# A change to a kernel

A Trainium2 kernel in raw Bass. Each change is traced through the code before it is run; then its result is given, and at the end why.

## The inputs

From the reference program:

~~~python
D_MODEL = 1024
BATCH = 1
SEQ = 256
DEPTH = 1
PLE_DIM = 256
D_POOL = 512
POOL_WINDOWS = (2, 4, 8, 16)
N_POOL_GROUPS = len(POOL_WINDOWS)
POOL_GROUP = D_POOL // N_POOL_GROUPS
D_ATTN = D_MODEL - D_POOL
N_HEADS = 8
HEAD_DIM = D_ATTN // N_HEADS
MOBA_BLOCK = 256
MOBA_TOPK = 3
Q_CHUNK = 32
NUM_BUCKETS = 32
MAX_DISTANCE = 128
D_FF = 2816
CONV_WIDTH = 3
EPS = 1e-6
D_IN = D_POOL + 3 * D_ATTN
DEPTH_2 = 2
CONV_WIDTH_2 = 512
CONV_K = 3
SWA_HEADS = 8
SWA_KV_HEADS = 2
SWA_HEAD_DIM = 64
WINDOW = 128
SWA_BLOCK = 128
GLA_HEADS = 4
GLA_DK = 64
GLA_DV = 128
GLA_GATE_RANK = 16
GLA_GATE_TAU = 16.0
GLA_CHUNK = 64
MLA_HEADS = 4
MLA_Q_RANK = 256
MLA_KV_RANK = 128
MLA_NOPE = 64
MLA_ROPE = 32
MLA_V = 128
MLA_BLOCK = 128
ROPE_THETA = 10000.0
D_FF_2 = ((-(-8 * D_MODEL // 3) + 255) // 256) * 256
ALPHA = (2.0 * DEPTH_2) ** 0.25
BETA = (8.0 * DEPTH_2) ** -0.25
LN_EPS = 1e-5
RMS_EPS = 1e-6
N_EVEN = (DEPTH_2 + 1) // 2
N_ODD = DEPTH_2 // 2
EVEN_IN = sum(EVEN_SPLITS)
def setup_inputs(seed=0):
    out = dict(first_inputs(seed))
    for name, value in second_inputs(seed + 1).items():
        if name != "x":
            out[name + "_2"] = value
    return out
def setup_inputs(seed=0):
    import zlib
    import numpy as np
    out = dict(_drawn_inputs(seed))
    spreads = {}
    factors = {'conv_b': 3.52,
     'ev_sinks_2': 8.0,
     'od_gla_w_gate_2': 3.902,
     'od_gla_b_gate_2': 8.0,
     'od_gla_norm_g_2': 8.0,
     'od_mla_q_norm_g_2': 8.0,
     'od_mla_kv_norm_g_2': 8.0}
    for name, (base, spread) in spreads.items():
        noise = np.random.default_rng([zlib.crc32(name.encode()), seed]).standard_normal(out[name].shape)
        drawn = base * np.exp(spread * noise) if base else spread * noise
        out[name] = __import__('jax').numpy.asarray(drawn.astype(out[name].dtype))
    for name, factor in factors.items():
        out[name] = (out[name] * factor).astype(out[name].dtype)
    return out
~~~

## The kernel

This version passes the check below. Parts that the changes do not touch are left out, as marked.

~~~python
from contextlib import ExitStack
import math
import numpy as np
import concourse.bass as bass
from concourse import mybir
F32 = mybir.dt.float32
F32R = mybir.dt.float32r
U8 = mybir.dt.uint8
ALU = mybir.AluOpType
ACT = mybir.ActivationFunctionType
AX_X = mybir.AxisListType.X
P = 128
SEQ = 256
D = 1024
NCH = D // P
# ... lines 16 to 20 left out
RMS_EPS, LN_EPS = 1e-6, 1e-5
BUCKETS, MAX_DISTANCE = 32, 128
# ... lines 23 to 39 left out
def centred(u):
# ... lines 41 to 68 left out
class Chain:
    def __init__(self, eng, sem):
        self.eng, self.sem, self.count = eng, sem, Cursor()
    def done(self, ins):
        self.count.n += 1
        return ins.then_inc(self.sem, 1)
    def settle(self):
        self.eng.wait_ge(self.sem, self.count.at())
def build(nc, d, out):
    with ExitStack() as ctx:
        def sb(name, shape, dt=F32):
            return ctx.enter_context(nc.sbuf_tensor(name, shape, dt))
# ... lines 81 to 94 left out
        sq = sb("sq", [P, NCH, SEQ])
        proj = sb("proj", [P, 16, SEQ])
        vtok = sb("vtok", [P, 2, 512])
        rinv = sb("rinv", [P, 512])
        tok_var = sb("tok_var", [P, 8])
        tok_rinv = sb("tok_rinv", [P, 8])
        tok_ffn = sb("tok_ffn", [P, 2])
        row_sq = sb("row_sq", [P, 4])
        row_var = sb("row_var", [P, 2])
# ... lines 104 to 109 stand in the diff
        row_mean = sb("row_mean", [P, SLOTS])
        shift_col = sb("shift_col", [P, 4])
# ... lines 112 to 115 left out
        mean_w = sb("mean_w", [P, 3, P])
# ... lines 117 to 125 left out
        ps = ctx.enter_context(nc.psum_tensor("ps", [P, 8, 512], F32))
# ... lines 127 to 146 left out
        gained = sq[:, :, :].rearrange("p a b -> p (a b)").rearrange("p (t n) -> p t n", t=2)
        result = y[:, :, :].rearrange("p a b -> p (a b)").rearrange("p (t n) -> p t n", t=2)
        wide = bias[:, :, :].rearrange("p a b -> p (a b)")
# ... lines 150 to 153 left out
        y_tok = y[:, :, :].rearrange("p a b -> p (a b)").rearrange("p (t n) -> p t n", t=2)
        gla_o = proj[:, 12:16, :].rearrange("p (a c) t -> p a (c t)", a=2)
# ... lines 156 to 162 stand in the diff
            level_done level_kept v_copied gla_out gla_sq gla_copied gla_normed gr_done
            mla_sq mla_normed rinv_ready mla_hi mla_split rope_done mla_evac
            shift_hi x_own x_scaled x_normed x_summed x_mean x_mean_copied x_centred vop_hi vop_lo
            act_step dve_step result_ready acc_done rinv_copied out_stored""".split()
        S = {n: sem(n) for n in names}
# ... lines 168 to 174 stand in the diff
        def chunk(b, c):
            return ps[:, b, c * SEQ:c * SEQ + SEQ]
        def acc(c):
            return chunk(c // 2, c % 2)
        def pair(t, i):
            return t[:, 2 * i:2 * i + 2, :]
# ... lines 181 to 199 left out
        def _(sp):
            sp.dma_start(vec[:], d["vec"]).then_inc(S["vec_loaded"], 16)
            sp.dma_start(pair(x, 0), pair(d["x"], 0)).then_inc(x_loaded[0], 16)
            sp.dma_start(raw[:, 0, :], d["stream"][0]).then_inc(raw_loaded[0], 16)
            for i in range(1, 4):
                sp.dma_start(pair(x, i), pair(d["x"], i)).then_inc(x_loaded[i], 16)
# ... lines 206 to 227 left out
        def _(pool):
            own = Chain(pool, S["x_own"])
            def chained(ins):
                own.done(ins)
                own.settle()
            def inverse_root(i):
                n = STATISTICS[i]
                pool.wait_ge(S["var_ready"], i + 1)
                m = pool.tensor_tensor(tok_rinv[:, 0:n], tok_var[:, 0:n], minus_half[:, 0:n], ALU.pow)
                m.then_inc(S["tok_rinv_ready"], 1)
# ... lines 238 to 241 left out
                                       ).then_inc(S["row_root_ready"], 1)
            pool.memset(mean_w[:, 0, :], 1.0 / D).then_inc(S["pool_const"], 1)
# ... lines 244 to 249 stand in the diff
            inverse_root(0)
            pool.wait_ge(S["table_copied"], 1)
            pool.dma_start(scratch.ap().rearrange("h (a b) -> h a b", a=2), table).then_inc(S["table_stored"], 16)
            pool.wait_ge(S["table_stored"], 16)
            pool.dma_start(bias[:, :, P:384], bass.AP(scratch, 0, [[1, P], [384, HEADS], [1, SEQ]])
                           ).then_inc(S["bias_loaded"], 16)
            pool.dma_start(bias[:, :, 0:P], bass.AP(scratch, P, [[1, P], [384, HEADS], [1, P]])
                           ).then_inc(S["bias_loaded"], 16)
            pool.wait_ge(S["late_loaded"], 16 * len(late_consts))
            pool.tensor_copy(gmask[:], gmask_f).then_inc(S["pool_const"], 1)
# ... lines 260 to 262 left out
            def sum_x(j=None):
# ... lines 264 to 267 left out
                pool.tensor_tensor(x_sum[:, 0, :], x_sum[:, 0, :], x_sum[:, 1, :], ALU.add).then_inc(S["x_summed"], 1)
# ... lines 269 to 273 left out
            def normed_x(gain, shift, layer, scaled, j):
                pool.wait_ge(S["rinv_copied"], scaled)
                for i in range(4):
                    chunk_passed(j + 2 + i)
                    own.done(pool.tensor_tensor(pair(sq, i), pair(y, i), over(rinv[:, 0:SEQ], 2), ALU.mult))
                own.settle()
                for c in range(NCH):
                    chunk_passed(j + 6 + c)
                    pool.tensor_scalar(x[:, c, :], sq[:, c, :], vcol(gain, layer * 8 + c),
                                       vcol(shift, layer * 8 + c), ALU.mult, ALU.add).then_inc(S["x_normed"], 1)
                norms[0] += 1
                pool.wait_ge(S["x_normed"], 8 * norms[0])
# ... lines 286 to 307 stand in the diff
        @block.tensor
        def _(pe):
# ... lines 310 to 320 left out
            def first_chunks(o, p, operand, hi=op_hi, lo=op_lo):
                slots = (unit.n % SLOTS, (unit.n + 1) % SLOTS)
                for part in (((0,), (1,)) if operand == 0 else ((0, 1),)):
                    pe.wait_ge(S["split_done"], unit.at(part[-1] + 1))
                    for k in range(NCH):
                        if k % 2 == 0:
                            pe.wait_ge(S["norm_hi"], 4 * operand + k // 2 + 1)
# ... lines 328 to 332 left out
                for k in range(NCH):
                    if k % 2 == 0:
                        pe.wait_ge(S["operand_ready"], 4 * operand + k // 2 + 1)
# ... lines 336 to 340 left out
            def out_chunk(o, hi=op_hi, lo=op_lo, half=None):
                s = take()
                for k in range(NCH) if half is None else range(4 * half, 4 * half + 4):
                    w = slice(k * P, k * P + P)
                    m = three(o, w_hi[:, s, w], w_lo[:, s, w], hi[:, k, :], lo[:, k, :], k == 0, k == NCH - 1)
                if half != 0:
                    given(m)
            def row_chunk(xh, xl, first, last, half=None):
                s = take()
                for t in range(2) if half is None else (half,):
                    a, b = xh[:, t * P:t * P + P], xl[:, t * P:t * P + P]
                    for f in range(2):
# ... lines 353 to 355 left out
                        m = pe.matmul(bank(2 * t + f), b, w_hi[:, s, n], start=False, stop=last,
                                      skip_group_check=True)
# ... lines 358 to 386 left out
            def in_chunk(xh, xl, first, last, by_bank=True, half=None, base=0):
                s = take()
                for c in range(NCH) if half is None else range(4 * half, 4 * half + 4):
                    w = slice(c * P, c * P + P)
                    m = three(chunk(base + c // 2, c % 2), w_hi[:, s, w], w_lo[:, s, w], xh, xl, first and c % 2 == 0, last,
                              skip_group_check=True)
# ... lines 393 to 408 left out
            def mean_of_x(o):
# ... lines 410 to 412 left out
                pe.matmul(o, mean_w[:, 0, :], x_sum[:, 0, :], start=True, stop=True).then_inc(S["x_mean"], 1)
# ... lines 414 to 417 left out
            def token_means(b, cols):
                parts = [(col, w, src) for col, w, chunks in cols for src in chunks]
                for i, (col, w, src) in enumerate(parts):
                    src = src() if callable(src) else src
                    for t in range(2):
                        m = pe.matmul(ps[:, b, col + t:col + t + 1], src[:, t * P:t * P + P], mean_w[:, w, 0:1],
# ... lines 424 to 435 stand in the diff
                pe.wait_ge(S["tok_rinv_ready"], spreads[0])
                for i, (col, b, at) in enumerate(places):
# ... lines 438 to 444 stand in the diff
                        pe.wait_ge(S["x_centred"], 12 + c // 2 + 1)
                    for t in range(2):
                        pe.matmul(ps[:, 2 * t + c // 4, c % 4 * P:c % 4 * P + P], x[:, c, t * P:t * P + P], alpha_ident[:],
                                  start=False, stop=False, skip_group_check=True)
            def feed_forward(operand, free, scaled, shifted=True, final=False):
                hi, lo, n = (op_hi_wide, op_lo_wide, SEQ + 2) if shifted else (op_hi, op_lo, SEQ)
                def up(c):
                    out_chunk(bank(4 + 2 * c, 0, n), hi, lo)
                    out_chunk(bank(5 + 2 * c, 0, n), hi, lo)
                def down(c, j, first=False, last=False):
                    pe.wait_ge(S["h_ready"], j)
# ... lines 456 to 465 stand in the diff
                down(0, j + 1, first=True)
# ... lines 467 to 514 left out
            def pair_values(g, v):
# ... lines 516 to 521 left out
                for e in range(2):
                    m = pe.matmul(ps[rows[e], 7, 384:512], v(e, 1), t[:, e, SEQ:384], start=False, stop=True,
                                  skip_group_check=True)
# ... lines 525 to 528 left out
            def mix_filler(c, mixed, half=None):
                pe.wait_ge(S["mix_ready"], mixed)
                in_chunk(mix_hi[:, c, :], mix_lo[:, c, :], c == 0, c == 7, half=half)
            for c in range(12):
                if c >= 4:
                    pe.wait_ge(S["evac"], EV_IN + c - 3)
                if c == 0:
                    first_chunks(chunk(0, 0), chunk(1, 0), 0)
                elif c > 1:
                    out_chunk(chunk(c % 4, 0))
# ... lines 539 to 549 stand in the diff
                pair_values(p, lambda e, t: vtok[:, t, p * P + e * 64:p * P + e * 64 + 64])
            for i in range(4):
                if i == 3:
                    pe.wait_ge(S["evac"], EV_IN + 12)
                    moba_scores(0)
                token_unit(512, op_hi, op_lo, 2 * i, 2, i == 3, banks=(6, 7))
                if i == 1:
                    pe.wait_ge(S["late_loaded"], 16 * len(late_consts))
                    pe.wait_ge(S["pooled"], 1)
                    pe.wait_ge(S["evac"], EV_IN + 10)
# ... lines 560 to 564 left out
            pe.wait_ge(S["evac"], EV_IN + 14)
# ... lines 566 to 590 left out
            pe.wait_ge(S["x_ready"], 8)
# ... lines 592 to 598 left out
            for c in range(18):
                if c >= 4:
                    pe.wait_ge(S["evac"], EV_EVEN + c - 3)
# ... lines 602 to 614 left out
            pe.wait_ge(S["evac"], EV_EVEN + 17)
            swa_scores(0)
            pe.wait_ge(S["evac"], EV_EVEN + 18)
# ... lines 618 to 624 left out
            pe.wait_ge(S["evac"], EV_EVEN + 19)
# ... lines 626 to 656 left out
            def diagonal():
                pe.wait_ge(S["evac"], EV_ODD + 5)
# ... lines 659 to 680 left out
            raw_operand = (op_hi_wide, op_lo_wide)
            for c in range(10):
                if c >= 3:
                    pe.wait_ge(S["evac"], EV_ODD + c - 2)
                if c == 0:
                    pe.wait_ge(S["z_ready"], 8)
# ... lines 687 to 695 stand in the diff
                    m.then_inc(S["gate_z"], 1)
                if c > 2:
                    out_chunk(bank(c % 3, 0, SEQ + 2), *raw_operand)
# ... lines 699 to 707 left out
            pe.wait_ge(S["evac"], EV_ODD + 9)
# ... lines 709 to 718 left out
            pe.wait_ge(S["evac"], EV_ODD + 10)
# ... lines 720 to 762 left out
            def mla_values(p):
# ... lines 764 to 766 left out
                for e in range(2):
                    h = 2 * p + e
                    pe.matmul(bank(4 + e, 0, SEQ), mv[:, 0, h * P:h * P + P], t[:, e, 0:SEQ], start=True, stop=False,
                              skip_group_check=True)
                    m = pe.matmul(bank(4 + e, P, P), mv[:, 1, h * P:h * P + P], t[:, e, SEQ:384], start=False, stop=True,
                                  skip_group_check=True)
# ... lines 773 to 800 left out
        def _(act):
# ... lines 802 to 817 left out
            def step(ahead=True):
                if ahead:
                    split_hi()
                unit.n += 1
# ... lines 822 to 827 left out
                else:
                    unit_done()
# ... lines 830 to 835 stand in the diff
                    act.activation(pair(sq, b), bank2(b), ACT.Square, scale=D ** -0.5, accum_out=row_sq[:, b:b + 1]
                                   ).then_inc(S["row_sq_ready"], 1)
# ... lines 838 to 841 left out
            def operand_piece(dst, src, ready, i):
                act.wait_ge(S[ready], seen[ready] + i + 1)
                act.activation(pair(dst, i), pair(src, i), ACT.Copy).then_inc(S["norm_hi"], 1)
            def operand_hi(src, ready, gain=None):
                for i in range(4):
                    if gain is None:
                        operand_piece(mix_hi, src, ready, i)
                    else:
                        act.wait_ge(S[ready], seen[ready] + i + 1)
                        for c in (2 * i, 2 * i + 1):
                            m = act.activation(op_hi[:, c, :], src[:, c, :], ACT.Copy, scale=vcol(gain, c))
                        m.then_inc(S["norm_hi"], 1)
# ... lines 854 to 859 stand in the diff
                accs[0] += 3
                act.wait_ge(S["units_done"], unit.at(-2))
                act.activation(op_hi_wide[:, :, SEQ:], vcol(shift, layer * 8, 8).unsqueeze(2).to_broadcast([P, NCH, 2]),
                               ACT.Copy).then_inc(S["shift_hi"], 1)
                for i in range(4):
                    act.wait_ge(S["z_ready"], ln[0] * 4 + i + 1)
                    for c in (2 * i, 2 * i + 1):
                        m = act.activation(op_hi[:, c, :], y[:, c, :], ACT.Copy, scale=vcol(gain, layer * 8 + c))
# ... lines 868 to 873 stand in the diff
                act.wait_ge(S["x_mean"], n)
                act.activation(x_mean_sb, chunk(b, 0), ACT.Copy).then_inc(S["x_mean_copied"], 1)
            def copy_out(dst, src, func=ACT.Copy, scale=1.0):
                act.activation(dst, src, func, scale=scale).then_inc(S["evac"], 1)
            def pair_exp(g, sink):
# ... lines 879 to 882 left out
                for b, cols in enumerate((slice(0, P), slice(P, 384))):
                    for e in range(2):
                        i = 2 * b + e
                        m = act.activation(pair_logit[:, r, e, cols], pair_logit[:, r, e, cols], ACT.Exp,
                                           bias=pair_stat[:, r, i:i + 1], accum_out=pair_stat[:, r, 4 + i:5 + i])
# ... lines 888 to 911 left out
            def feed_forward(convolve, late=0, mean=0):
                j0 = hidden.n
# ... lines 914 to 919 stand in the diff
                    else:
                        m = act.activation(gate[:, c, :], gate_n[:, c, :], ACT.Silu, bias=shift_col[:, c:c + 1])
# ... lines 922 to 952 left out
            act.wait_ge(S["pool_const"], 1)
            own.done(act.activation(first[:], mean_w[:, 0, 0:1], ACT.Copy))
            act.wait_ge(S["vec_loaded"], 16)
            for i in range(4):
# ... lines 957 to 959 left out
                m.then_inc(S["norm_hi"], 1)
                if i == 0:
                    split_hi()
            for _ in range(3):
# ... lines 964 to 971 stand in the diff
            v_units = unit.n
            def moba_values_ready():
                act.wait_ge(S["units_done"], v_units)
                for t in range(2):
                    copy_out(vtok[:, t, :], bank(6 + t), scale=tok_rinv[:, t:t + 1])
            pair_attention(0, moba_values_ready)
            row_squares()
            scaled_row(0)
            operand_hi(x, "x_ready", gain="g_ffn_pre")
# ... lines 981 to 985 left out
            operand_hi(x, "x_ready")
            step()
            step()
            for c in range(NCH):
                step()
                unit_done()
                act.activation(sq[:, c, :], chunk(c % 4, 0), ACT.Sigmoid).then_inc(S["sig_done"], 1)
# ... lines 993 to 1010 left out
            def fade(i):
                act.wait_ge(S["span_done"], i)
                if i > 2:
                    act.wait_ge(S["faded"], i - 2)
# ... lines 1015 to 1020 stand in the diff
                    own.settle()
                    own.done(act.activation(soft, soft, ACT.Exp, scale=-1.0))
                    own.settle()
                    act.activation(soft, soft, ACT.Ln, bias=1.0).then_inc(S["softplus_done"], 1)
                if c == 4:
                    for i in range(4):
                        act.wait_ge(S["x_scaled"], i + 1)
                        for k in (2 * i, 2 * i + 1):
                            act.activation(x[:, k, :], sq[:, k, :], ACT.Identity, bias=vcol("ln_ffn_b", k),
# ... lines 1030 to 1036 left out
                if c == 7:
                    for i in range(4):
                        act.wait_ge(S["x_normed"], 8 + 2 * i + 2)
                        act.activation(pair(mix_hi, i), pair(x, i), ACT.Copy).then_inc(S["vop_hi"], 1)
                if c == 8:
                    act.wait_ge(S["evac"], EV_ODD + 8)
                    own.done(act.activation(sq[:, 4:6, :], proj[:, 0:2, :], ACT.Square))
                    act.activation(sq[:, 6, :], proj[:, 3, :], ACT.Square).then_inc(S["mla_sq"], 1)
# ... lines 1045 to 1063 left out
            act.wait_ge(S["evac"], EV_ODD + 10)
# ... lines 1065 to 1068 left out
            for a in range(2):
                act.activation(pair(sq, a), bank2(2 + a), ACT.Square).then_inc(S["gla_sq"], 1)
# ... lines 1071 to 1073 left out
            for i in range(2):
                step()
                unit_done()
                act.activation(proj[:, 10 + i, :], chunk(7 - i, 0), ACT.Silu).then_inc(S["gr_done"], 1)
# ... lines 1078 to 1105 left out
        def _(dve):
            own = Chain(dve, S["dve_step"])
            unit, split, stats, hidden, head_count, ln = (Cursor() for _ in range(6))
# ... lines 1109 to 1119 left out
            def step(ahead=True):
                if ahead:
                    split_lo()
                unit.n += 1
            def unit_done():
                dve.wait_ge(S["units_done"], unit.at())
            def chained(ins):
                own.done(ins)
                own.settle()
# ... lines 1129 to 1134 left out
            accs = [0]
            def sum_squares(half):
# ... lines 1137 to 1152 stand in the diff
            def lo_piece(i, src, hi=op_hi, lo=op_lo):
                hi_n[0] += 1
                dve.wait_ge(S["norm_hi"], hi_n[0])
                if callable(src):
                    for c in (2 * i, 2 * i + 1):
                        m = src(c)
                else:
                    m = dve.tensor_tensor(pair(lo, i), pair(src, i), fp(pair(hi, i)), ALU.subtract)
                m.then_inc(S["operand_ready"], 1)
            def post_norm(n, gain, eps, operand=None):
                def variance(t):
                    dve.wait_ge(S["row_sq_ready"], 4 * n + 2 * t + 2)
                    dve.tensor_scalar(row_var[:, t:t + 1], row_sq[:, 2 * t:2 * t + 1], row_sq[:, 2 * t + 1:2 * t + 2],
                                      eps(t), ALU.add, ALU.add).then_inc(S["row_var_ready"], 1)
# ... lines 1167 to 1176 left out
                for i in range(4):
# ... lines 1178 to 1180 left out
                    m.then_inc(S["x_ready"], 1)
# ... lines 1182 to 1192 left out
            def last_layer_norm(n):
                def piece(v, t, f):
                    return v[:, t, f * 512:f * 512 + 512]
                def variance(t):
                    dve.wait_ge(S["row_sq_ready"], 4 * n + 2 * t + 2)
                    dve.tensor_scalar(row_var[:, t:t + 1], row_sq[:, 2 * t:2 * t + 1], row_sq[:, 2 * t + 1:2 * t + 2],
                                      LN_EPS, ALU.add, ALU.add).then_inc(S["row_var_ready"], 1)
# ... lines 1200 to 1221 left out
            def layer_norm(gain, shift, layer):
# ... lines 1223 to 1229 left out
                for b in range(4):
                    acc_complete(b)
                    dve.scalar_tensor_tensor(pair(y, b), pair(x, b), ALPHA, bank2(b), ALU.mult, ALU.add
                                             ).then_inc(S["z_ready"], 1)
# ... lines 1234 to 1240 left out
            def put_mix(c, n, src, to_hi=mix_hi, to_lo=mix_lo):
                hi, lo = to_hi[:, c:c + n, :], to_lo[:, c:c + n, :]
                chained(dve.tensor_copy(hi, src))
                dve.tensor_tensor(lo, src, fp(hi), ALU.subtract).then_inc(S["mix_ready"], n)
# ... lines 1245 to 1285 left out
            def pair_mix(g, turned):
                dve.wait_ge(S["pair_summed"], g + 1)
                c = 4 + g % 4
                hi, lo = (v[:, c, :].rearrange("p (t k) -> p t k", t=2) for v in (mix_hi, mix_lo))
                src = ps[:, 6:8, 384:512][:, :, ::-1] if turned else ps[:, 6:8, 384:512]
                chained(dve.tensor_copy(hi, src))
                dve.tensor_tensor(lo, src, fp(hi), ALU.subtract).then_inc(S["mix_ready"], 1)
            def pair_attention(g, tile, turned, sink=False):
# ... lines 1294 to 1308 left out
                step()
# ... lines 1310 to 1319 stand in the diff
                dve.wait_ge(S["p_hi_done"], 1)
                dve.tensor_tensor(p_lo[:], pt[:], fp(p_hi[:]), ALU.subtract).then_inc(S["p_split"], 1)
            def feed_forward(convolve, late=0, deferred=False):
                j0 = hidden.n
                def wcol(at, j):
                    return vec[:, bass.ds(j + (VEC["conv_w"] + at), 1)] if not isinstance(j, int) else \
                        vec[:, j + VEC["conv_w"] + at:j + VEC["conv_w"] + at + 1]
# ... lines 1327 to 1337 stand in the diff
                                step(ahead=False)
                        else:
                            step(ahead=not (late and isinstance(j, int) and j == NFF - 1))
                        if part == 0:
                            unit_done()
                            g = gate_n[:, c, :]
                            if convolve:
                                chained(dve.tensor_tensor(g, chunk(4 + 2 * c, 0), rinv[:, 0:SEQ], ALU.mult))
                                chained(dve.tensor_scalar(conv[:, c, :], g, wcol(2 * NFF, j), wcol(3 * NFF, j),
# ... lines 1347 to 1349 left out
                                dve.scalar_tensor_tensor(conv[:, c, 2:], g[:, 0:SEQ - 2], wcol(0, j), conv[:, c, 2:],
                                                         ALU.mult, ALU.add).then_inc(S["conv_done"], 1)
# ... lines 1352 to 1356 left out
                    if convolve:
                        dve.wait_ge(S["gate_act"], j + (j0 + 1))
                        chained(dve.tensor_tensor(h_fp[:, c, :], gate[:, c, :], chunk(5 + 2 * c, 0), ALU.mult))
                    else:
                        chained(dve.tensor_tensor(conv[:, c, :], chunk(5 + 2 * c, 0), rinv[:, 0:SEQ], ALU.mult))
                        dve.wait_ge(S["gate_act"], j + (j0 + 1))
                        chained(dve.scalar_tensor_tensor(h_fp[:, c, :], conv[:, c, :], bank(5 + 2 * c, SEQ, 1),
                                                         gate[:, c, :], ALU.add, ALU.mult))
                    chained(dve.tensor_copy(h_hi[:, c, :], h_fp[:, c, :]))
                    dve.tensor_tensor(h_lo[:, c, :], h_fp[:, c, :], fp(h_hi[:, c, :]), ALU.subtract
# ... lines 1367 to 1375 stand in the diff
                    split_p()
                step()
# ... lines 1378 to 1380 left out
                turns, per = NFF // 2 - 3, 8 + 2 * convolve
# ... lines 1382 to 1399 left out
            for i in range(4):
                hi_n[0] += 1
                dve.wait_ge(S["norm_hi"], hi_n[0])
# ... lines 1403 to 1405 left out
                m.then_inc(S["operand_ready"], 1)
# ... lines 1407 to 1411 left out
            sum_squares(1)
# ... lines 1413 to 1424 stand in the diff
                                           (proj[:, c, :], chunk(c % 4, 0), rinv[:, 0:SEQ]))
                    dve.scalar_tensor_tensor(q_out[:, :, ::-1], q_in, DH ** -0.5, q_rinv, ALU.mult, ALU.mult
                                             ).then_inc(S["evac"], 1)
                elif c < 12:
                    unit_done()
                    dve.tensor_tensor(u_pad[:, c, 16:] if c < 4 else proj[:, c, :], chunk(c % 4, 0), rinv[:, 0:SEQ],
                                      ALU.mult).then_inc(S["evac"], 1)
                if c == 5:
                    dve.wait_ge(S["evac"], EV_IN + 4)
                    n = 16 + SEQ
                    chained(dve.tensor_tensor(pad_b[:, :, 1:n], u_pad[:, :, 1:n], u_pad[:, :, 0:n - 1], ALU.add))
                    chained(dve.tensor_tensor(pad_c[:, 1:4, 2:n], pad_b[:, 1:4, 2:n], pad_b[:, 1:4, 0:n - 2], ALU.add))
                if c == 6:
                    chained(dve.tensor_tensor(pad_b[:, 2:4, 4:n], pad_c[:, 2:4, 4:n], pad_c[:, 2:4, 0:n - 4], ALU.add))
                    chained(dve.tensor_tensor(pad_c[:, 3, 8:n], pad_b[:, 3, 8:n], pad_b[:, 3, 0:n - 8], ALU.add))
                if c == 7:
                    sums = [pad_b, pad_c, pad_b, pad_c]
                    for g in range(4):
                        own.done(dve.scalar_tensor_tensor(proj[:, g, :], sums[g][:, g, 16:], 0.5 ** (g + 1),
                                                          u_pad[:, g, 16:], ALU.mult, ALU.subtract))
                    own.settle()
# ... lines 1446 to 1450 left out
                if c == 14:
                    dve.wait_ge(S["pool_mixed"], 1)
                    for g in range(4):
                        src = chunk(g // 2, g % 2)
# ... lines 1455 to 1466 left out
            for c in range(NCH):
# ... lines 1468 to 1471 left out
                if c % 2:
                    m.then_inc(S["x_ready"], 1)
# ... lines 1474 to 1476 left out
            for c in range(18):
                step()
                if c == 12:
                    dve.wait_ge(S["evac"], EV_EVEN + 12)
# ... lines 1481 to 1531 left out
            turned_k = y[lo_q, 0:3, :]
# ... lines 1533 to 1543 stand in the diff
                    chained(dve.tensor_tensor(dst, chunk(b, 0), rinv[:, 0:SEQ], ALU.mult))
                    m = dve.tensor_scalar(dst, dst, bank(b, SEQ, 1), 0.125 if c in (1, 2) else 1.0, ALU.add, ALU.mult)
                    if c == 0:
                        chained(m)
                        m = dve.memset(proj[32:33, 2, :], 1.0)
                else:
                    own.done(dve.tensor_tensor(dst, chunk(b, 0), rinv[:, 0:SEQ], ALU.mult))
                    m = dve.tensor_copy(shift_col[:, c - 8:c - 7], bank(b, SEQ, 1))
                m.then_inc(S["evac"], 1)
# ... lines 1553 to 1570 left out
                if c == 8:
                    own.done(dve.tensor_tensor(turned_k[:, 0, :], proj[lo_q, 2, :], cos, ALU.mult))
                    chained(dve.tensor_tensor(turned_k[:, 1, :], proj[hi_q, 2, :], sin, ALU.mult))
                    chained(dve.tensor_tensor(turned_k[:, 2, :], turned_k[:, 0, :], turned_k[:, 1, :], ALU.add))
                    own.done(dve.tensor_copy(mk[lo_q, :, :], over(turned_k[:, 2, :], 4)))
            step()
            hand_statistic(1, RMS_EPS)
            faded_pair(6)
# ... lines 1579 to 1585 stand in the diff
                own.done(dve.scalar_tensor_tensor(y[:, j, :], proj[:, j, :], vcol("q_g", j), rinv[:, 0:SEQ],
                                                  ALU.mult, ALU.mult))
            dve.scalar_tensor_tensor(y[:, 2, :], proj[:, 3, :], vcol("kv_g", 0), rinv[:, SEQ:512],
# ... lines 1589 to 1609 left out
            own.settle()
            dve.tensor_tensor(mq[lo_q, :, :], mq[lo_q, :, :], turned, ALU.add).then_inc(S["rope_done"], 1)
            step()
            hand_statistic(4, RMS_EPS)
            step()
            def gla_gate(a):
                dve.wait_ge(S["gr_done"], 2 + 2 * a)
# ... lines 1617 to 1623 stand in the diff
                                         ).then_inc(S["gla_normed"], 1)
            dve.wait_ge(S["gla_normed"], 2)
# ... lines 1626 to 1705 left out
def constants():
# ... lines 1707 to 1709 left out
    half = BUCKETS // 2
# ... lines 1711 to 1766 left out
~~~

## The check

Each version is built for the chip and then run in the instruction-level simulator with its race detector on. The run must end, and the outputs must be finite and agree with the reference within bounds. A version can fail by a data race, a semaphore race, a deadlock, NaN or inf, wrong values, a read of memory that it has not written, or a refusal by the build. The simulator fills memory that was never written with NaN and refuses most reads of bytes that still belong to an earlier tile.

## Change 1, to the kernel above

~~~diff
--- before.py
+++ after.py
@@ -104,6 +104,8 @@
         row_root = sb("row_root", [P, 2])
         first = sb("first", [P, 1])
         minus_half = sb("minus_half", [P, 8])
+        eps_col = sb("eps_col", [P, 2])
+        root_warm = sb("root_warm", [P, 1])
         bias = sb("bias", [P, HEADS, 384])
         pair_stat = sb("pair_stat", [P, 2, 16])
         work = sb("work", [P, 17, SEQ])
@@ -156,7 +158,7 @@
         names = """vec_loaded consts_loaded late_loaded pool_const table_ready table_copied table_stored bias_loaded
             pair_scored pair_read pair_shift pair_exp pair_scaled pair_turned pair_copied pair_summed v_turned
             split_hi_done split_done units_done sq_ready sq_summed mean_done
-            stat_done var_ready tok_rinv_ready spread_done x_ready norm_hi operand_ready z_ready centred evac
+            stat_done square_mean_done std_ready var_ready tok_rinv_ready spread_done x_ready norm_hi operand_ready z_ready centred evac
             row_sq_ready row_var_ready alpha_ready last_loaded row_root_ready rows_dve rows_act rows_turned
             pooled pool_mixed mix_ready conv_done gate_act h_ready scaled
             p_hi_done p_split sig_done gate_z softplus_done gate_summed span_done fade faded faded_cleared
@@ -168,7 +170,7 @@
         raw_loaded = [sem(f"raw_loaded_{s}") for s in range(SLOTS)]
         EV_IN, EV_EVEN, EV_ODD = 0, 14, 14 + 19
         x_loaded = [sem(f"x_loaded_{i}") for i in range(4)]
-        STATISTICS = (2, 2, 2, 2, 4, 8, 2)
+        STATISTICS = (2, 4, 8)
         x_mean_sb = x_sum[:, 1, :]
         def bank(b, a=0, n=512):
             return ps[:, b, a:a + n]
@@ -244,6 +246,8 @@
             pool.memset(mean_w[:, 1, :], 1.0 / 256).then_inc(S["pool_const"], 1)
             pool.memset(mean_w[:, 2, :], 1.0 / 128).then_inc(S["pool_const"], 1)
             pool.memset(minus_half[:], -0.5).then_inc(S["pool_const"], 1)
+            pool.memset(eps_col[:, 0:1], RMS_EPS).then_inc(S["pool_const"], 1)
+            pool.memset(eps_col[:, 1:2], LN_EPS).then_inc(S["pool_const"], 1)
             pool.memset(pad_b[:, :, 0:16], 0.0).then_inc(S["pool_const"], 1)
             pool.memset(pad_c[:, :, 0:16], 0.0).then_inc(S["pool_const"], 1)
             pool.memset(u_pad[:, :, 0:16], 0.0).then_inc(S["pool_const"], 1)
@@ -286,22 +290,18 @@
                 sum_x(j + 14)
             norms = [0]
             row_roots(0)
-            inverse_root(1)
             row_roots(1)
             pool.wait_ge(S["operand_ready"], 16)
             sum_x()
             centre_x(1)
-            inverse_root(2)
             normed_x("ln_mix_g", "ln_mix_b", 0, 2, NFF)
             centre_x(2)
             pool.memset(faded[0], 0.0).then_inc(S["faded_cleared"], 1)
-            inverse_root(3)
             norms[0] += 1
-            inverse_root(4)
+            inverse_root(1)
             pool.wait_ge(S["vop_lo"], 4)
             centre_x(3)
-            inverse_root(5)
-            inverse_root(6)
+            inverse_root(2)
             normed_x("ln_mix_g", "ln_mix_b", 1, 4, 2 * NFF)
             centre_x(4)
             row_roots(2)
@@ -424,12 +424,10 @@
                                       start=i + t == 0, stop=i + 1 == len(parts), skip_group_check=True)
                 m.then_inc(S["stat_done"], 1)
             def square_mean(b):
-                def src(c):
-                    if c % 4 == 0:
-                        sums[0] += 1
-                        pe.wait_ge(S["sq_summed"], sums[0])
-                    return sq[:, c, :]
-                token_means(b, [(0, 0, [lambda c=c: src(c) for c in (0, 1, 4)])])
+                sums[0] += 1
+                pe.wait_ge(S["sq_summed"], sums[0])
+                pe.matmul(chunk(b, 0), mean_w[:, 0, :], sq[:, 0, :], start=True, stop=True, skip_group_check=True
+                          ).then_inc(S["square_mean_done"], 1)
             sums = [0]
             def spread(places):
                 spreads[0] += 1
@@ -438,7 +436,7 @@
                     m = pe.matmul(bank(b, at, P), tok_rinv[:, col:col + 1].to_broadcast([P, P]), ident[:],
                                   start=True, stop=True)
                 m.then_inc(S["spread_done"], 1)
-            spreads = [0]
+            spreads = [1]
             def add_residual():
                 for c in range(NCH):
                     if c % 2 == 0:
@@ -456,10 +454,11 @@
                     (in_chunk if shifted and not final else row_chunk)(h_hi[:, c, :], h_lo[:, c, :], first, last)
                 j = hidden.n
                 first_chunks(bank(4, 0, n), bank(5, 0, n), operand, hi, lo)
+                out_chunk(bank(6, 0, n), hi, lo, half=0)
                 pe.wait_ge(S[free[0]], free[1])
                 square_mean(0)
-                out_chunk(bank(6, 0, n), hi, lo, half=0)
-                spread([(0, 0, SEQ), (1, 0, SEQ + P)])
+                if not shifted:
+                    token_means(1, [(0, 0, [sq[:, 0, :]])])
                 out_chunk(bank(6, 0, n), hi, lo, half=1)
                 out_chunk(bank(7, 0, n), hi, lo)
                 pe.wait_ge(S["rinv_copied"], scaled)
@@ -539,11 +538,10 @@
                 if c == 0:
                     pe.wait_ge(S["pool_const"], 4)
                     square_mean(6)
+                    token_means(5, [(0, 0, [sq[:, 0, :]])])
                     pe.wait_ge(S["consts_loaded"], 16 * len(consts))
                     pe.matmul(ps[0:HEADS, 7, 0:384], rel[:], strip, start=True, stop=True
                               ).then_inc(S["table_ready"], 1)
-                if c == 2:
-                    spread([(0, 6, SEQ), (1, 6, SEQ + P)])
             def moba_scores(p):
                 pair_scores(p, lambda e: proj[e * 64:e * 64 + 64, 4 + p, :], lambda e: proj[e * 64:e * 64 + 64, 8 + p, :])
             def moba_values(p):
@@ -687,9 +685,7 @@
                     first_chunks(bank(0, 0, SEQ + 2), bank(1, 0, SEQ + 2), 5, *raw_operand)
                     square_mean(6)
                 if c == 2:
-                    out_chunk(bank(2, 0, SEQ + 2), *raw_operand, half=0)
-                    spread([(0, 6, SEQ), (1, 6, SEQ + P)])
-                    out_chunk(bank(2, 0, SEQ + 2), *raw_operand, half=1)
+                    out_chunk(bank(2, 0, SEQ + 2), *raw_operand)
                 if c == 3:
                     for t in range(2):
                         m = pe.matmul(bank(7, t * SEQ, SEQ), proj[0:33, 2, t * P:t * P + P], w_gate[:, 0:256], start=True, stop=True)
@@ -830,6 +826,14 @@
             accs = [0]
             def squares(i, src):
                 act.activation(pair(sq, i), src, ACT.Square).then_inc(S["sq_ready"], 1)
+            def load_root():
+                act.activation(root_warm[:], eps_col[:, 0:1], ACT.Sqrt)
+            def take_root(b, eps):
+                roots[0] += 1
+                act.wait_ge(S["square_mean_done"], roots[0])
+                act.activation(rinv[:, SEQ:512], chunk(b, 0), ACT.Sqrt, bias=eps_col[:, eps:eps + 1]
+                               ).then_inc(S["std_ready"], 1)
+            roots = [0]
             def row_squares():
                 for b in range(4):
                     acc_complete(b)
@@ -854,6 +858,7 @@
                 if gain is not None:
                     for i in range(4):
                         squares(i, pair(src, i))
+                    load_root()
                 seen[ready] += 4
             seen = {"x_ready": 0}
             def normed_operand(gain, shift, layer):
@@ -868,6 +873,7 @@
                     m.then_inc(S["norm_hi"], 1)
                 for i in range(4):
                     squares(i, pair(y, i))
+                load_root()
                 ln[0] += 1
             ln = [0]
             def copy_mean(n, b=6):
@@ -914,6 +920,8 @@
                 def hidden_chunk(c, j):
                     for part in range(2):
                         step(ahead=not (late and isinstance(j, int) and j == NFF - 1))
+                        if part == 0 and isinstance(j, int) and j == 0:
+                            take_root(0, 0 if convolve else 1)
                     act.wait_ge(S["conv_done"], j + (j0 + 1))
                     if convolve:
                         m = act.activation(gate[:, c, :], conv[:, c, :], ACT.Gelu_apprx_tanh)
@@ -964,8 +972,12 @@
                 split_hi()
             for i in range(4):
                 squares(i, pair(x, i))
+            act.wait_ge(S["pool_const"], 6)
+            load_root()
             for c in range(16):
                 step()
+                if c == 0:
+                    take_root(6, 0)
                 if c == 6:
                     for name, ap in late_consts:
                         act.dma_start(ap, d[name]).then_inc(S["late_loaded"], 16)
@@ -1015,6 +1027,8 @@
                 act.activation(gee[:, i % 2, :], bank(6 + i % 2), ACT.Exp, scale=1.0 / GLA_TAU).then_inc(S["fade"], 1)
             for c in range(10):
                 step()
+                if c == 0:
+                    take_root(6, 1)
                 if c == 3:
                     act.wait_ge(S["gate_z"], 1)
                     own.done(act.activation(soft, bank(7), ACT.Abs))
@@ -1137,16 +1151,16 @@
                 i = 2 * half
                 sq_seen[0] += 2
                 dve.wait_ge(S["sq_ready"], sq_seen[0])
-                m = dve.tensor_tensor(pair(sq, i), pair(sq, i), pair(sq, i + 1), ALU.add)
+                own.done(dve.tensor_tensor(pair(sq, i), pair(sq, i), pair(sq, i + 1), ALU.add))
                 if half:
-                    chained(m)
-                    m = dve.tensor_tensor(sq[:, 4, :], sq[:, 4, :], sq[:, 5, :], ALU.add)
-                m.then_inc(S["sq_summed"], 1)
+                    own.settle()
+                    chained(dve.tensor_tensor(pair(sq, 0), pair(sq, 0), pair(sq, 2), ALU.add))
+                    dve.tensor_tensor(sq[:, 0, :], sq[:, 0, :], sq[:, 1, :], ALU.add).then_inc(S["sq_summed"], 1)
             sq_seen = [0]
             def hand_statistic(b, eps):
                 n = STATISTICS[stats.n]
                 stats.n += 1
-                dve.wait_ge(S["stat_done"], stats.n)
+                dve.wait_ge(S["stat_done"], stats.n + (stats.n > 1))
                 if stats.n > 1:
                     dve.wait_ge(S["tok_rinv_ready"], stats.n - 1)
                 dve.tensor_scalar(tok_var[:, 0:n], bank(b, 0, n), eps, None, ALU.add).then_inc(S["var_ready"], 1)
@@ -1310,10 +1324,10 @@
                 pair_mix(g + 3, turned)
                 step()
                 step()
-            def copy_rinv(b):
+            def invert_root():
                 rinvs[0] += 1
-                dve.wait_ge(S["spread_done"], stats.n)
-                dve.tensor_copy(rinv[:, 0:SEQ], chunk(b, 1)).then_inc(S["rinv_copied"], 1)
+                dve.wait_ge(S["std_ready"], rinvs[0] + 1)
+                dve.reciprocal(rinv[:, 0:SEQ], rinv[:, SEQ:512]).then_inc(S["rinv_copied"], 1)
                 dve.wait_ge(S["rinv_copied"], rinvs[0])
             rinvs = [0]
             def split_p():
@@ -1327,11 +1341,11 @@
                 def hidden_chunk(c, j):
                     begins = isinstance(j, int) and j == 0
                     if begins:
-                        eps = RMS_EPS if convolve else LN_EPS
-                        hand_statistic(0, eps)
-                        dve.wait_ge(S["tok_rinv_ready"], stats.n)
                         step()
-                        copy_rinv(0)
+                        invert_root()
+                        if convolve:
+                            dve.wait_ge(S["stat_done"], 2)
+                            dve.tensor_scalar(tok_ffn[:], bank(1, 0, 2), RMS_EPS, RMS_EPS, ALU.add, ALU.mult)
                     for part in range(2):
                         if begins:
                             if part:
@@ -1367,9 +1381,6 @@
                                       ).then_inc(S["h_ready"], 1)
                     if begins:
                         split_lo()
-                        if convolve:
-                            dve.wait_ge(S["var_ready"], stats.n)
-                            own.done(dve.tensor_scalar(tok_ffn[:], tok_var[:, 0:2], eps, None, ALU.mult))
                 hidden_chunk(0, 0)
                 hidden_chunk(1, 1)
                 if convolve:
@@ -1413,12 +1424,12 @@
             for c in range(16):
                 step()
                 if c == 0:
-                    hand_statistic(6, RMS_EPS)
+                    hand_statistic(5, RMS_EPS)
                     dve.wait_ge(S["table_ready"], 1)
                     dve.tensor_copy(table, ps[0:HEADS, 7, 0:384].rearrange("h (a b) -> h a b", a=2)
                                     ).then_inc(S["table_copied"], 1)
-                    dve.wait_ge(S["spread_done"], 1)
-                    chained(dve.tensor_copy(rinv[:, 0:SEQ], chunk(6, 1)))
+                    dve.wait_ge(S["std_ready"], 1)
+                    chained(dve.reciprocal(rinv[:, 0:SEQ], rinv[:, SEQ:512]))
                 if 4 <= c < 8:
                     unit_done()
                     q_out, q_in, q_rinv = (v.rearrange("p (t k) -> p t k", t=2) for v in
@@ -1533,11 +1544,8 @@
             places = (2, 6, 7, 4, 5, 0, 1, 3, 8, 9)
             for c in range(10):
                 if c == 0:
-                    hand_statistic(6, LN_EPS)
-                    dve.wait_ge(S["tok_rinv_ready"], stats.n)
-                step()
-                if c == 0:
-                    copy_rinv(6)
+                    invert_root()
+                step()
                 unit_done()
                 dst, b = proj[:, places[c], :], c % 3
                 if c < 8:
@@ -1579,7 +1587,7 @@
             keep(5)
             step()
             faded_pair(7)
-            dve.wait_ge(S["spread_done"], stats.n)
+            dve.wait_ge(S["spread_done"], stats.n - 1)
             dve.tensor_copy(rinv[:], bank(1)).then_inc(S["rinv_ready"], 1)
             dve.wait_ge(S["rinv_ready"], 1)
             for j in range(2):
@@ -1617,7 +1625,7 @@
                 o, gr = gla_o[:, a, :], proj[:, 8 + 2 * a:10 + 2 * a, :].rearrange("p c t -> p (c t)")
                 chained(dve.tensor_tensor(o, o, gr, ALU.mult))
                 put_mix(2 * a, 2, o.rearrange("p (c t) -> p c t", c=2), op_hi, op_lo)
-            dve.wait_ge(S["spread_done"], stats.n)
+            dve.wait_ge(S["spread_done"], stats.n - 1)
             dve.wait_ge(S["gla_copied"], 1)
             for a in range(2):
                 dve.scalar_tensor_tensor(gla_o[:, a, :], gla_o[:, a, :], vcol("gla_g", 0), bank(2 + a), ALU.mult, ALU.mult
~~~

### Trace

1. Hunks in order.
- New SBUF `eps_col` [P,2] and `root_warm` [P,1].
- New semaphores `square_mean_done` and `std_ready`.
- `STATISTICS` becomes (2,4,8).
- Two Pool memsets with `pool_const` increments go in before the `pad_b`, `pad_c` and `u_pad` memsets.
- Pool `inverse_root` calls drop from seven to three.
- `square_mean` becomes one matmul into `chunk(b, 0)`, and `spreads` starts at 1.
- FFN on PE: `half=0` moves up, the spread goes, and `token_means(1, ...)` is added when not shifted.
- First projection: `token_means(5, ...)` added, spread at c == 2 removed. Odd layer: spread removed.
- ACT: `load_root` and `take_root` write `root_warm` and `rinv[:, SEQ:512]`.
- DVE: `sum_squares` folds into `sq[:, 0, :]`. `copy_rinv` becomes `invert_root`, and `tok_ffn` is read from bank 1. `hand_statistic(5)` is used, and `spread_done` waits become `stats.n - 1`.

2. Sum of squares. Half 0 does chunks 0,1 += 2,3. Half 1 does chunks 4,5 += 6,7, settles, then chunks 0,1 += 4,5, settles, then chunk 0 += chunk 1. All eight chunks are in `sq[:, 0, :]`. `sq_summed` rises once per norm, and `sums[0]` rises once per call. With `mean_w[:, 0, :]` = 1/D as a 128-column stationary operand, every output partition holds the mean. The values are right, and Sqrt plus `dve.reciprocal` gives the same quantity as the old power of -0.5.

3. `std_ready` counts. `square_mean` runs at the first projection, FFN 1, FFN 2, the odd projection and the last FFN: five. `take_root` runs five times in the same order. DVE waits 1 first, then `rinvs[0] + 1` = 2, 3, 4, 5. `rinv_copied` reaches 4, as `normed_x(..., 2, ...)` and `(..., 4, ...)` expect. Closed.

4. `stat_done` counts. Increment 1 is the bank 5 statistic, 2 the FFN 1 statistic, 3 and 4 the 4-column and 8-column ones. `hand_statistic` waits 1, then 2 + 1 = 3, then 4. FFN 1 waits 2 explicitly. PE spreads wait `tok_rinv_ready` 2 and 3, matching Pool's second and third roots. `spread_done` is 1 and 2 against `stats.n - 1` = 1 and 2. Closed.

5. Does the moved `out_chunk(..., half=0)` hang the FFN? It needs the third unit's split. ACT and DVE split units ahead of use (on ACT `split_hi` runs four times before the first `step`), so both halves of that split are issued before either engine waits on the mean. In the odd projection DVE inverts before its step, but PE calls `square_mean(6)` directly after `first_chunks`, which needs two units only. The bodies of `split_hi` and `take` are left out; nothing printed closes a cycle.

6. PSUM. FFN 1: ACT reads bank 0 and PE writes bank 1, so the banks differ. DVE reads bank 1 for `tok_ffn`, while `down(0, j + 1, first=True)` overwrites it. `down` waits on `h_ready`, which DVE raises later in its FIFO stream. First projection: ACT reads bank 6, DVE reads bank 5, and PE writes bank 7 next. The odd projection has bank 6 read while bank 2 is written. No collision shows.

7. `eps_col` is written at `pool_const` counts 5 and 6, and ACT waits `pool_const` 6 before the first `load_root`. PE's wait for 4 still covers `mean_w` and `minus_half`. Sqrt bias and output are legal on ScalarE. Closed for these bytes.

8. The removed waits. Before, DVE at c == 0 had `dve.wait_ge(S["spread_done"], 1)`. PE's spread waited `tok_rinv_ready` 1, which Pool raised in `inverse_root(0)`, after the `pad_b`, `pad_c` and `u_pad` memsets. That chain ordered those memsets before DVE. It is replaced by `dve.wait_ge(S["std_ready"], 1)`.

9. Following the new chain back: `std_ready` 1 comes from ACT after `square_mean_done` 1 and `pool_const` 6. PE supplies the first after `pool_const` 4. Count 6 is the second `eps_col` memset. `pad_b` is 7, `pad_c` is 8 and `u_pad` is 9. So the chain stops one memset short of the pads.

10. What do the pads meet? At c == 5 DVE waits `evac` EV_IN + 4, raised by DVE itself for c = 0 to 3 as printed, then reads `u_pad[:, :, 0:n - 1]`, whose columns 0 to 15 are Pool's zeros. It also writes `pad_b[:, :, 1:n]`, overlapping Pool's memset of columns 0 to 15. At c == 5 the next line writes `pad_c` from column 2. Could another printed wait carry Pool to DVE by then? `table_copied` runs from DVE to Pool, the wrong way. `hand_statistic(5)` with `stats.n` = 1 skips the `tok_rinv_ready` wait. `units_done` comes from PE, which no longer waits on Pool past count 4. None closes it.

11. Left-out DVE lines might hold a `pool_const` wait. A stale count of 7, which formerly covered all three pads, would now cover `pad_b` only. A count of 9 or more would reach the pads, but no printed line shows one.

12. A second casualty of the same removal: `copy_out(vtok[:, t, :], bank(6 + t), scale=tok_rinv[:, t:t + 1])` on ACT reads Pool's `tok_rinv`. Formerly the PE spread waited `tok_rinv_ready` 1, and later `units_done` and DVE's copy carried that to ACT. Now `spreads = [1]` leaves no printed PE wait for value 1, and DVE's printed wait comes only in its second `hand_statistic`, much later. The printed guard is `act.wait_ge(S["units_done"], v_units)`. A `bias_loaded` wait may lie in left-out lines, but that DMA is issued after the power instruction. The Trainium skill's GPSIMD page says completion gates only what waits on the instruction's semaphore, and `table_stored` is not that semaphore. This read also lacks its printed order.

13. `tok_ffn` is written with no `own.done`; many chained DVE instructions follow before its use, each settled later in the FIFO. Weak suspicion, not pursued to a failure.

14. Ranking. Counts, values and banks hold. The earliest fault is the unordered pair of the `pad_b`/`pad_c`/`u_pad` memsets and DVE's c == 5 accesses; the `tok_rinv` read follows. Timing would normally leave the values right, so a race report is the expected form, with the left-out waits as the remaining doubt.

Verdict before the run: it fails with a data race (chance of passing: 24 in 100).

### Result

The version failed with a data race.

~~~text
RaceCondition: Single-core race (core 0)
READ(work) without proper synchronization with prior op WRITE(work) which is Pool instruction #13, but this READ is only synchronized with Pool instructions through #10.
Prior Instruction I-152 :  PL Memset out=[dt.float32@work_set:[[4352, 128], [272, 4], [1, 16]]] mode=Const constant=0  update:S[pool_const]++1
Current Instruction I-5698 : DVE TensorTensor wait:S[evac]>=4 out=[dt.float32@work_set+1089:[[4352, 128], [272, 4], [1, 271]]] in=[dt.float32@work_set+1:[[4352, 128], [272, 4], [1, 271]], dt.float32@work_set:[[4352, 128], [272, 4], [1, 271]]] op=AluOpType.add  update:S[dve_step]++1
~~~

## Trying a fix

Steps 9 and 10 found it: the prior memset, Pool instruction #13, is `u_pad`; #10 is the second `eps_col` memset, counted by `pool_const` 6, and the reader is DVE's c == 5 add after `evac` 4. Steps 11 and 12 name the sibling slips, mended too.

~~~diff
--- before.py
+++ after.py
@@ -159,5 +159,5 @@
             pair_scored pair_read pair_shift pair_exp pair_scaled pair_turned pair_copied pair_summed v_turned
             split_hi_done split_done units_done sq_ready sq_summed mean_done
-            stat_done square_mean_done std_ready var_ready tok_rinv_ready spread_done x_ready norm_hi operand_ready z_ready centred evac
+            stat_done square_mean_done std_ready eps_ready var_ready tok_rinv_ready spread_done x_ready norm_hi operand_ready z_ready centred evac
             row_sq_ready row_var_ready alpha_ready last_loaded row_root_ready rows_dve rows_act rows_turned
             pooled pool_mixed mix_ready conv_done gate_act h_ready scaled
@@ -247,9 +247,9 @@
             pool.memset(mean_w[:, 2, :], 1.0 / 128).then_inc(S["pool_const"], 1)
             pool.memset(minus_half[:], -0.5).then_inc(S["pool_const"], 1)
-            pool.memset(eps_col[:, 0:1], RMS_EPS).then_inc(S["pool_const"], 1)
-            pool.memset(eps_col[:, 1:2], LN_EPS).then_inc(S["pool_const"], 1)
             pool.memset(pad_b[:, :, 0:16], 0.0).then_inc(S["pool_const"], 1)
             pool.memset(pad_c[:, :, 0:16], 0.0).then_inc(S["pool_const"], 1)
             pool.memset(u_pad[:, :, 0:16], 0.0).then_inc(S["pool_const"], 1)
+            pool.memset(eps_col[:, 0:1], RMS_EPS).then_inc(S["eps_ready"], 1)
+            pool.memset(eps_col[:, 1:2], LN_EPS).then_inc(S["eps_ready"], 1)
             inverse_root(0)
             pool.wait_ge(S["table_copied"], 1)
@@ -973,5 +973,5 @@
             for i in range(4):
                 squares(i, pair(x, i))
-            act.wait_ge(S["pool_const"], 6)
+            act.wait_ge(S["eps_ready"], 2)
             load_root()
             for c in range(16):
@@ -985,4 +985,5 @@
             def moba_values_ready():
                 act.wait_ge(S["units_done"], v_units)
+                act.wait_ge(S["tok_rinv_ready"], 1)
                 for t in range(2):
                     copy_out(vtok[:, t, :], bank(6 + t), scale=tok_rinv[:, t:t + 1])
~~~

ACT's wait for `eps_ready` 2 now follows all three pad memsets, and `std_ready` 1 carries that order to DVE. `pool_const` regains its former counts, so any left-out wait keeps its meaning. ACT waits for `tok_rinv_ready` 1 before `vtok`; Pool raises it without needing that copy. One semaphore is added. The main risk is another order lost with the removed spreads in left-out lines; a pass is likelier than not. Chance of passing: 77 in 100.

The patched version passed the check.

The pass confirms the repaired set, but no run tested the `vtok` wait or the restored `pool_const` counts alone, and the patched version was not run on a chip. "Steps 11 and 12 name the sibling slips" overstates step 11, which only supposes a left-out wait. The patch cures the fault. ACT's first `load_root` now also waits for the pads; with the `eps_col` memsets left ahead of the pads, a DVE wait at c == 5 for the last pad memset would order the pads without that.

## Why change 1 failed

The rule comes from the Trainium skill's overview: engines run independently, and unsynchronized access to the same memory is a real hazard. Before the change, the printed lines protected the pads only through the spread's handshake, because Pool raised the root's semaphore after zeroing them. A chip could therefore read stale pad columns. No printed wait forbids it (not run).

The trace in hindsight. The verdict before the run was right, and by the real cause. Steps 8 to 10 decided it, and they hold.

Step 11 rested on left-out lines; the message settles whether a hidden wait carried DVE past the pads before this access: none did. It does not settle whether another left-out count had gone stale. Step 12 named a second read without a printed order, `tok_rinv` on ACT. The patched version does not have it, because `act.wait_ge(S["tok_rinv_ready"], 1)` stands before the copy. Whether left-out lines ordered that read in change 1, and so whether it would have been reported next, no run shows. Step 13 left `tok_ffn` unresolved; the patched version keeps those lines and passes the simulator.

To carry over. When a change replaces a cross-engine handshake, list every earlier access that the old wait also ordered, reads of bytes that are later overwritten included (here the Pool memsets and the write of `tok_rinv`), and recount whether the new wait, or another chain, reaches each of them before the next conflicting access.
